# A change to a kernel

A Trainium2 kernel in Tile for eight cores. Each change is traced through the code before it is run; then its result is given, and at the end why.

## The inputs

From the reference program:

~~~python
D_MODEL = 1024
BATCH = 1
SEQ = 1024
DEPTH = 2
D_MIX = D_MODEL
GLA_HEADS = 4
GLA_WIDTH = D_MIX // 2
GLA_DV = GLA_WIDTH // GLA_HEADS
GLA_DK = GLA_DV // 2
GLA_LOWRANK = 16
GLA_TAU = 16.0
GLA_CHUNK = 64
DIL_HEADS = 4
DIL_WIDTH = D_MIX - GLA_WIDTH
DIL_HD = DIL_WIDTH // DIL_HEADS
DIL_PATTERNS = ((128, 1), (512, 4), (2048, 16))
ROPE_THETA = 10000.0
EPS = 1e-6
IN_SIZES = (GLA_HEADS * GLA_DK, GLA_HEADS * GLA_DK, GLA_WIDTH, GLA_WIDTH, GLA_LOWRANK,
            DIL_WIDTH, DIL_WIDTH, DIL_WIDTH, DIL_WIDTH)
IN_COLS = sum(IN_SIZES)
kernel_name = "hybrid_gla_dilated_parallel_heads"
_drawn_inputs = setup_float32
def setup_float32(seed: int = 0) -> dict:
    key = jax.random.key(0)
    ks = jax.random.split(key, 14)
    f = jnp.float32
    nrm = lambda k, shape, s: jax.random.normal(k, shape, f) * s
    return {
        "x": nrm(ks[0], (BATCH, SEQ, D_MODEL), 1.0),
        "c": nrm(ks[1], (BATCH, D_MODEL), 1.0),
        "w_ada": nrm(ks[2], (DEPTH, D_MODEL, 3 * D_MODEL), D_MODEL ** -0.5),
        "b_ada": nrm(ks[3], (DEPTH, 3 * D_MODEL), 0.02),
        "g_pre": 1.0 + nrm(ks[4], (DEPTH, D_MODEL), 0.02),
        "w_in": nrm(ks[5], (DEPTH, D_MODEL, IN_COLS), D_MODEL ** -0.5),
        "w_gate_up": nrm(ks[6], (DEPTH, GLA_LOWRANK, GLA_HEADS * GLA_DK), GLA_LOWRANK ** -0.5),
        "b_gate_up": nrm(ks[7], (DEPTH, GLA_HEADS * GLA_DK), 0.1),
        "g_gla": 1.0 + nrm(ks[8], (DEPTH, GLA_WIDTH), 0.02),
        "g_dil": 1.0 + nrm(ks[9], (DEPTH, DIL_WIDTH), 0.02),
        "w_out": nrm(ks[10], (DEPTH, D_MIX, D_MODEL), D_MIX ** -0.5),
        "g_post": 1.0 + nrm(ks[11], (DEPTH, D_MODEL), 0.02),
    }
def setup_float32(seed=0):
    import zlib
    import numpy as np
    out = dict(_drawn_inputs(seed))
    spreads = {}
    factors = {'g_gla': 4.886, 'g_dil': 5.12, 'g_post': 3.809}
    for name, (base, spread) in spreads.items():
        noise = np.random.default_rng([zlib.crc32(name.encode()), seed]).standard_normal(out[name].shape)
        drawn = base * np.exp(spread * noise) if base else spread * noise
        out[name] = __import__('jax').numpy.asarray(drawn.astype(out[name].dtype))
    for name, factor in factors.items():
        out[name] = (out[name] * factor).astype(out[name].dtype)
    return out
def setup_inputs():
    return {k: jnp.asarray(v).astype(jnp.bfloat16) for k, v in setup_float32(0).items()}
~~~

## The kernel

This version passes the check below. Lines that stand in the diff are not repeated here, as marked.

~~~python
import contextlib
import numpy as np
import ml_dtypes
import concourse.bass as bass
from concourse import mybir
BF = mybir.dt.bfloat16
F32 = mybir.dt.float32
ACT = mybir.ActivationFunctionType
ALU = mybir.AluOpType
AX = mybir.AxisListType
GROUPS = [list(range(8))]
EPS = 1e-6
NEG = -1e30
def input_shard_spec():
    r8 = ("core_a", "core_b", "hbm")
    return {
        "x": (None, r8, None),
        "w_ada": (None, None, r8),
        "b_ada": (None, r8),
    }
def make_tables():
    n = np.arange(128)
    u, tm = n // 64, n % 64
    same = u[:, None] == u[None, :]
    le = tm[:, None] <= tm[None, :]
    tb = (same & le) / 16.0
    te = (same & ~le) / 16.0
    ind = np.stack([(u == 0), (u == 1)], 1) / 16.0
    amask = (same & le).astype(np.float32)
    ident = np.eye(128)
    rot = np.zeros((128, 128))
    for m in range(64):
        rot[m + 64, m] = -1.0
        rot[m, m + 64] = 1.0
    ones = np.ones((128, 128))
    mean = np.full((128, 128), 1.0 / 128.0)
    q = np.arange(128)[:, None]
    k = np.arange(128)[None, :]
    own_add, own_c = [], []
    for dl in (3, 2, 1, 0):
        d = 128 * dl + q - k
        c = ((d >= 0) & (d <= 64)).astype(int) + ((d >= 0) & (d <= 256) & (d % 2 == 0)) + ((d >= 0) & (d % 8 == 0))
        own_add.append(np.where(c > 0, 0.0, NEG))
        own_c.append(c.T.astype(np.float32))
    own_c += [np.ones((128, 128)), np.ones((128, 128))]
    oth = []
    for s in range(2):
        row = []
        for dl in (1, 0):
            dist = 2 * (128 * dl + q - k) + 2 * s - 1
            row.append(np.where((dist >= 0) & (dist <= 128), 0.0, NEG))
        oth.append(np.concatenate(row, 1))
    cst = np.concatenate([tb, -tb, te, ind, amask, ident, rot, ones, mean] + own_add + own_c, 1)
    f = 10000.0 ** (-np.arange(0, 128, 2, dtype=np.float64) / 128.0)
    cs = np.zeros((2, 128, 1024))
    for par in range(2):
        ang = np.concatenate([f, f])[:, None] * (2 * np.arange(512) + par)[None, :]
        cs[par, :, :512] = np.cos(ang)
        cs[par, :, 512:] = np.sin(ang)
    b = ml_dtypes.bfloat16
    return cst.astype(b), np.stack(oth, 0).astype(b), cs.astype(b)
O_TB, O_NB, O_TE, O_IND = 0, 128, 256, 384
O_AM = 386
O_ID = O_AM + 128
O_ROT = O_ID + 128
O_ONE = O_ROT + 128
O_MEAN = O_ONE + 128
O_ADD = O_MEAN + 128
O_C = O_ADD + 512
O_END = O_C + 768
def kernel(tc, ins, outs):
    nc = tc.nc
    x_d, out_d = ins["x"], outs[0]
    cst_np, oth_np, cs_np = make_tables()
    idn_d = nc.inline_tensor(np.eye(128).astype(ml_dtypes.bfloat16), name="idn_tab")
    cst_d = nc.inline_tensor(cst_np, name="cst_tab")
    oth_d = nc.inline_tensor(oth_np, name="oth_tab")
    cs_d = nc.inline_tensor(cs_np, name="cs_tab")
    flag_d = nc.inline_tensor(np.stack([np.zeros((128, 1)), np.ones((128, 1))]).astype(np.float32), name="flag_tab")
    pid = nc.partition_id()
    s_ = pid % 2
    h_ = pid // 2
    half_ = pid // 4
    with contextlib.ExitStack() as es:
        es.enter_context(nc.allow_low_precision("bf16 compute"))
        es.enter_context(nc.allow_non_contiguous_dma("small vectors"))
        P1 = es.enter_context(tc.sbuf_pool(name="p1", bufs=1))
        P2 = es.enter_context(tc.sbuf_pool(name="p2", bufs=1))
        P3 = es.enter_context(tc.sbuf_pool(name="p3", bufs=2))
        PB = es.enter_context(tc.psum_pool(name="pb", bufs=2))
        PS = es.enter_context(tc.psum_pool(name="ps", bufs=4))
        def ps(dt=F32):
            return PS.tile([128, 512 if dt == F32 else 1024], dt, name="bank")
        def ps2():
            return PB.tile([128, 1024], F32, name="wide")
        nc.scalar.preload_act_table_set("natural_log_exp_and_others")
        modT = [P1.tile([128, 8, 3], F32, name=f"modT{l}") for l in range(2)]
        hP = [[P1.tile([128, 2, 8, 128], BF, name=f"hP{l}_{i}") for i in range(4)] for l in range(2)]
        stR = [P1.tile([64, 8, 128], BF, name=f"stR{l}") for l in range(2)]
        rg = [P1.tile([128, 8, 128], BF, name=f"rg{l}") for l in range(2)]
        rd = [P1.tile([128, 8, 64], BF, name=f"rd{l}") for l in range(2)]
# ... lines 102 to 108 stand in the diff
        csr = P1.tile([128, 2, 1024], BF, name="csr")
        oth = P1.tile([128, 256], BF, name="oth")
        flag = P1.tile([128, 1], F32, name="flag")
        W = [P1.tile([128, 8, 960], BF, name=f"W{l}") for l in range(2)]
        wlr = [P1.tile([128, 8, 16], BF, name=f"wlr{l}") for l in range(2)]
        wup = [P1.tile([16, 64], BF, name=f"wup{l}") for l in range(2)]
        bgz = [P1.tile([128, 64], BF, name=f"bgz{l}") for l in range(2)]
        wo = [P1.tile([128, 8, 1024], BF, name=f"wo{l}", tag="wo") for l in range(2)]
# ... lines 117 to 122 stand in the diff
        nc.vector.memset(dd[:, 0:1], 1.0)
        for l in range(2):
            nc.vector.memset(bgz[l][:], 0.0)
        SEG = {"q": (0, 0, 64), "k": (64, 256, 64), "v": (192, 512, 128), "z": (320, 1024, 128),
               "K": (576, 2064, 128), "Q": (448, 1552, 128), "V": (704, 2576, 128), "Z": (832, 3088, 128)}
        def load_seg(eng, l, names):
            wv = ins["w_in"][l].rearrange("(k p) c -> p k c", p=128)
            for nm in names:
                dst, off, n = SEG[nm]
                eng.dma_start(out=W[l][:, :, dst:dst + n], in_=wv[:, :, bass.ds(h_ * n + off, n)])
        def load_lr(eng, l):
            wv = ins["w_in"][l].rearrange("(k p) c -> p k c", p=128)
            eng.dma_start(out=wlr[l][:], in_=wv[:, :, 1536:1552])
# ... lines 136 to 163 stand in the diff
                load_lr(nc.sync, 1)
                load_seg(nc.sync, 1, "qkvKQzZV")
        ident = idn[:]
        onesm = cst[:, O_ONE:O_ONE + 128]
        meanm = cst[:, O_MEAN:O_MEAN + 128]
        cc = es.enter_context(tc.collective(replica_groups=GROUPS, shared_outs=shared, sems=18))
        sems = list(cc.sems)
        def bcast(dst, src, **kw):
            sem = sems.pop(0)
            inc = cc.remote_dma_broadcast_einops(dst, src, remote_sem=sem, **kw)
            cc.wait_inc(sem, inc, acquire=[dst])
        def rstd_of(ss, n, name):
            t = P2.tile([128, 1], F32, name=name + "_a")
            nc.scalar.activation(t[:], ss, ACT.Ln, scale=1.0 / n, bias=epst[:])
            o = P2.tile([128, 1], F32, name=name + "_b")
# ... lines 179 to 187 stand in the diff
        r = P1.tile([128, 8], F32, name="c_r")
# ... lines 189 to 194 stand in the diff
            for m in range(3):
                for k in range(8):
# ... lines 197 to 203 stand in the diff
            nc.vector.scalar_tensor_tensor(gs[:], mt[:, 8:16], 1.0, VT[:, 8 + 8 * l:16 + 8 * l], ALU.add, ALU.mult)
            mods[l] = (mt, gs)
# ... lines 206 to 212 stand in the diff
            for hf in range(2):
                pg = ps()
                for d in range(4):
                    nc.tensor.matmul(pg[:, d * 128:(d + 1) * 128], ggx[:, hf * 4 + d, :], ident, start=True, stop=True)
                nc.scalar.copy(ggb[:, hf * 512:(hf + 1) * 512], pg[:])
            return ggb
        def fold_gate(l):
            plr = ps(BF)
            for k in range(8):
                nc.tensor.transpose(plr[0:16, k * 128:(k + 1) * 128], wlr[l][:, k, :], ident)
            lrT = P2.tile([16, 1024], BF, name="lrT")
            nc.vector.tensor_copy(lrT[:], plr[0:16, 0:1024])
            pwz = ps()
            for k in range(8):
                nc.tensor.matmul(pwz[:, k * 64:(k + 1) * 64], lrT[:, k * 128:(k + 1) * 128], wup[l][:], start=True, stop=True)
            nc.vector.tensor_copy(W[l][:, :, 128:192], pwz[:].rearrange("p (k c) -> p k c", k=8))
        def send_h(l, xbf, rs):
            mt, gs = mods[l]
            dg = P2.tile([128, 128], BF, name="dg")
# ... lines 232 to 246 stand in the diff
            nc.scalar.activation(e[:], e[:], ACT.Ln, bias=1.0)
            r = P2.tile([128, 512], BF, name="sg_r")
            nc.scalar.activation(r[:], e[:], ACT.Exp, scale=-1.0)
            zg = P2.tile([128, 512], BF, name=name, tag=name)
            nc.vector.scalar_tensor_tensor(zg[:], pz[:], g, r[:], ALU.mult, ALU.mult)
            return zg
        def layer(l, xt, last, hook):
            w = W[l]
            def hk(k):
                return hP[l][k // 2][:, k % 2]
            def own(k):
                return hk(k).rearrange("p r (j q) -> p (r j) q", q=2)[:, :, bass.ds(s_, 1)].rearrange("p a q -> p (a q)")
# ... lines 259 to 274 stand in the diff
            nc.scalar.activation(la_a[:], pgv[:, :, 128:192], ACT.Abs)
            la_e = P2.tile([128, 4, 64], F32, name="la_e")
            nc.scalar.activation(la_e[:], la_a[:], ACT.Exp, scale=-1.0)
            la_l = P2.tile([128, 4, 64], F32, name="la_l")
# ... lines 279 to 313 stand in the diff
                nc.tensor.matmul(pcs[0:64, u * 512 + t * 128:u * 512 + (t + 1) * 128], kend[64 * u:64 * u + 64, t, :],
                                 gv[64 * u:64 * u + 64, t, :], start=True, stop=True)
            Sf = P2.tile([64, 8, 128], F32, name="Sf")
            Sb = P2.tile([64, 8, 128], BF, name="Sb")
            def cs_of(n):
                return pcs[0:64, (n % 2) * 512 + (n // 2) * 128:(n % 2) * 512 + (n // 2 + 1) * 128]
            nc.vector.tensor_copy(Sf[:, 0, :], cs_of(0))
# ... lines 321 to 328 stand in the diff
            qeT = P2.tile([64, 512], BF, name="qeT")
# ... lines 330 to 341 stand in the diff
                o = P2.tile([128, 512], BF, name=f"roped{i}")
                if i == 0:
                    nc.scalar.mul(o[:], pr[:], 128.0 ** -0.5)
                else:
# ... lines 346 to 377 stand in the diff
                q_b = qT[:, b * 128:(b + 1) * 128]
                nc.tensor.matmul(sc_[:, 512 - no:512], q_b, kO[:, 0:no], start=True, stop=False)
                nc.tensor.matmul(sc_[:, 512 - no:512], ident, cst[:, O_ADD + 512 - no:O_ADD + 512], start=False, stop=True)
                nc.tensor.matmul(sc_[:, 512:512 + nx], q_b, kX[:, no - nx:no], start=True, stop=False)
                nc.tensor.matmul(sc_[:, 512:512 + nx], ident, oth[:, 256 - nx:256], start=False, stop=True)
                nm = P3.tile([128, 1], F32, name="nm")
                nc.vector.tensor_reduce(nm[:], sc_[:, 512 - no:512 + nx], AX.X, ALU.max, negate=True)
                pr = P3.tile([128, 768], BF, name="prob")
                nc.scalar.activation(pr[:, 0:no + nx], sc_[:, 512 - no:512 + nx], ACT.Exp, bias=nm[:])
                return pr
            def weigh(b, pr):
                nch = b + 1 + (2 if b else 1)
                pt = ps(BF)
                for j in range(nch):
                    nc.tensor.transpose(pt[:, j * 128:(j + 1) * 128], pr[:, j * 128:(j + 1) * 128], ident)
                pT = P3.tile([128, 768], BF, name="pT")
                c0 = O_C + 128 * (3 - b)
                nc.vector.tensor_tensor(pT[:, 0:nch * 128], pt[:, 0:nch * 128], cst[:, c0:c0 + nch * 128], ALU.mult)
                return pT
            def pv(b, pT, pO, pD, c):
                nch = b + 1 + (2 if b else 1)
                for j in range(nch):
                    vt = vr[:, 0, j, :] if j <= b else vr[:, 1, b - (nch - 1 - j), :]
                    nc.tensor.matmul(pO[:, c:c + 128], vt, pT[:, j * 128:(j + 1) * 128], start=(j == 0), stop=(j == nch - 1))
                for j in range(nch):
                    nc.tensor.matmul(pD[:, c:c + 128], onesm, pT[:, j * 128:(j + 1) * 128], start=(j == 0), stop=(j == nch - 1))
            yd = P1.tile([128, 8, 64], BF, name=f"yd{l}", tag="yd")
            ydf = yd[:].rearrange("p a b -> p (a b)")
            def finish(b0, pOD):
                c = slice(b0 * 128, b0 * 128 + 256)
                sqd = P3.tile([128, 256], BF, name="sqd")
                nc.scalar.activation(sqd[:], pOD[:, 0:256], ACT.Square)
                ed = P3.tile([128, 256], F32, name="ed")
                nc.scalar.activation(ed[:], pOD[:, 256:512], ACT.Square, scale=EPS ** 0.5)
                pmd = ps()
                nc.tensor.matmul(pmd[:, 0:256], meanm, sqd[:], start=True, stop=True)
                ozd = P3.tile([128, 256], BF, name="ozd")
                nc.vector.tensor_tensor(ozd[:], pOD[:, 0:256], zgD[:, c], ALU.mult)
                nc.vector.tensor_tensor(ed[:], pmd[:, 0:256], ed[:], ALU.add)
                nc.scalar.activation(ed[:], ed[:], ACT.Ln)
                rzd = P3.tile([128, 256], BF, name="rzd")
                nc.scalar.activation(rzd[:], ed[:], ACT.Exp, scale=-0.5)
# ... lines 420 to 429 stand in the diff
            for n in range(1, 8):
                nc.tensor.matmul(po[:, n * 64:(n + 1) * 64], Sb[:, n - 1, :], qeT[:, n * 64:(n + 1) * 64], start=False, stop=False)
            nc.tensor.matmul(po[:], stR[l][:, bass.ds(h_ * 2, 1), :].rearrange("p a f -> p (a f)"),
                             qdT[:].rearrange("p n i -> p (n i)"), start=False, stop=True)
            sq = P2.tile([128, 512], BF, name="sq")
            nc.scalar.activation(sq[:], po[:], ACT.Square)
            oz = P2.tile([128, 512], BF, name="oz")
            nc.vector.tensor_tensor(oz[:], po[:], zgG[:], ALU.mult)
            pm = ps()
            nc.tensor.matmul(pm[:], meanm, sq[:], start=True, stop=True)
            pOD1 = ps()
            pv(3, pT3, pOD1[:, 0:256], pOD1[:, 256:512], 128)
            pT2 = weigh(2, pr2)
            pr0 = scores(0)
            rl = P2.tile([128, 512], F32, name="rl")
            nc.scalar.activation(rl[:], pm[:], ACT.Ln, bias=epst[:])
            rr = P2.tile([128, 512], BF, name="rr")
            nc.scalar.activation(rr[:], rl[:], ACT.Exp, scale=-0.5)
            yg = P1.tile([128, 2, 512], BF, name=f"yg{l}", tag="yg")
            nc.vector.tensor_tensor(yg[:, 0, :], oz[:], rr[:], ALU.mult)
            nc.vector.tensor_tensor(yg[:, 1, :], oz[:], rr[:], ALU.mult)
            bcast(rg[l][:], yg[:].rearrange("p a (t f) -> p (a t) f", t=4), rearrange="R p S f -> S p R f")
            pv(2, pT2, pOD1[:, 0:256], pOD1[:, 256:512], 0)
            pT1 = weigh(1, pr1)
            finish(2, pOD1)
            pOD0 = ps()
            pv(1, pT1, pOD0[:, 0:256], pOD0[:, 256:512], 128)
            pT0 = weigh(0, pr0)
            pv(0, pT0, pOD0[:, 0:256], pOD0[:, 256:512], 0)
            finish(0, pOD0)
            bcast(rd[l][:], yd[:], rearrange="R p S f -> S p R f")
# ... lines 461 to 488 stand in the diff
                cs = slice(hf * 512, (hf + 1) * 512)
                nc.vector.scalar_tensor_tensor(xn[:, cs], uu[:, cs], rs[:], xt[:, cs], ALU.mult, ALU.add)
# ... lines 491 to 522 stand in the diff
            eng.dma_start(out=ov[:, :, hf * 512:(hf + 1) * 512], in_=fin[hf][:])
~~~

## The check

Each version is built for the chip and then run in the instruction-level simulator with its race detector on. The run must end, and the outputs must be finite and agree with the reference within bounds. A version can fail by a data race, a semaphore race, a deadlock, NaN or inf, wrong values, a read of memory that it has not written, or a refusal by the build. The simulator fills memory that was never written with NaN and refuses most reads of bytes that still belong to an earlier tile. Tile gives a tile its slot at its first write; tiles of one tag take their slots in the order in which the code first writes them, while other ready work may be reordered; a deadlock over slots is found when the kernel is built.

## Change 1, to the kernel above

~~~diff
--- before.py
+++ after.py
@@ -102,7 +102,8 @@
         fin = [P1.tile([128, 8, 512], BF, name=f"fin{i}") for i in range(2)]
         shared = [t[:] for t in (modT + hP[0] + hP[1] + stR + rg + rd + fin)]
         xb = P1.tile([128, 1024], BF, name="xb")
-        vec = P1.tile([50, 128], BF, name="vec")
+        vecA = P1.tile([30, 128], BF, name="vecA")
+        vecB = P1.tile([20, 128], BF, name="vecB")
         idn = P1.tile([128, 128], BF, name="idn")
         wa = [P1.tile([128, 8, 384], BF, name=f"wa{l}", tag="wa") for l in range(2)]
         cst = P1.tile([128, O_END], BF, name="cst")
@@ -117,6 +118,8 @@
         gate_t = [P1.tile([128, 4], BF, name=f"gate_t{l}") for l in range(2)]
         epst = P1.tile([128, 1], F32, name="epst")
         nc.vector.memset(epst[:], EPS)
+        warm = P1.tile([128, 512], BF, name="warm")
+        nc.vector.memset(warm[:], 0.0)
         zero8 = P1.tile([64, 8], F32, name="zero8")
         nc.vector.memset(zero8[:], 0.0)
         dd = P1.tile([64, 9], F32, name="dd")
@@ -136,28 +139,31 @@
             eng.dma_start(out=wup[l][:], in_=ins["w_gate_up"][l][:, bass.ds(h_ * 64, 64)])
             eng.dma_start(out=bgz[l][0:1, :], in_=ins["b_gate_up"][l:l + 1, bass.ds(h_ * 64, 64)])
         nc.sync.dma_start(out=xb[:], in_=x_d[0])
-        nc.scalar.dma_start(out=vec[0:8, :], in_=ins["c"][0].rearrange("(k p) -> k p", p=128))
+        nc.scalar.dma_start(out=vecA[0:8, :], in_=ins["c"][0].rearrange("(k p) -> k p", p=128))
         nc.sync.dma_start(out=idn[:], in_=idn_d[:, :])
-        nc.scalar.dma_start(out=vec[8:24, :], in_=ins["g_pre"].rearrange("l (k p) -> (l k) p", p=128))
-        nc.scalar.dma_start(out=vec[40:46, :], in_=ins["b_ada"].rearrange("l (k p) -> (l k) p", p=128))
+        nc.scalar.dma_start(out=vecA[8:24, :], in_=ins["g_pre"].rearrange("l (k p) -> (l k) p", p=128))
+        nc.scalar.dma_start(out=vecA[24:30, :], in_=ins["b_ada"].rearrange("l (k p) -> (l k) p", p=128))
         nc.sync.dma_start(out=wa[0][:], in_=ins["w_ada"][0].rearrange("(k p) c -> p k c", p=128))
-        nc.sync.dma_start(out=vec[24:40, :], in_=ins["g_post"].rearrange("l (k p) -> (l k) p", p=128))
-        nc.sync.dma_start(out=vec[46:48, :], in_=ins["g_gla"][:, bass.ds(h_ * 128, 128)])
-        nc.sync.dma_start(out=vec[48:50, :], in_=ins["g_dil"][:, bass.ds(h_ * 128, 128)])
         load_lr(nc.sync, 0)
         load_seg(nc.sync, 0, "qkv")
-        def late_loads():
-            load_seg(nc.scalar, 0, "K")
-            nc.scalar.dma_start(out=cst[:, 0:O_ADD], in_=cst_d[:, 0:O_ADD])
-            load_seg(nc.scalar, 0, "Qz")
-            nc.scalar.dma_start(out=csr[:, 0, :], in_=cs_d[bass.ds(s_, 1), :, :].rearrange("a p n -> p (a n)"))
-            nc.scalar.dma_start(out=csr[:, 1, :], in_=cs_d[bass.ds(1 - s_, 1), :, :].rearrange("a p n -> p (a n)"))
-            nc.scalar.dma_start(out=flag[:], in_=flag_d[bass.ds(s_, 1), :, :].rearrange("a p n -> p (a n)"))
-            load_seg(nc.scalar, 0, "ZV")
-            nc.scalar.dma_start(out=oth[:], in_=oth_d[bass.ds(s_, 1), :, :].rearrange("a p n -> p (a n)"))
-            nc.scalar.dma_start(out=cst[:, O_ADD:O_END], in_=cst_d[:, O_ADD:O_END])
+        nc.sync.dma_start(out=vecB[0:16, :], in_=ins["g_post"].rearrange("l (k p) -> (l k) p", p=128))
+        nc.sync.dma_start(out=vecB[16:18, :], in_=ins["g_gla"][:, bass.ds(h_ * 128, 128)])
+        nc.sync.dma_start(out=vecB[18:20, :], in_=ins["g_dil"][:, bass.ds(h_ * 128, 128)])
+        def after(dst, src):
+            nc.gpsimd.tensor_copy(dst, src)
+        def late_loads(src):
+            after(W[0][0:1, 0, 320:960], src[0:1, 0:640])
+            load_seg(nc.sync, 0, "K")
+            nc.sync.dma_start(out=cst[:, 0:O_ADD], in_=cst_d[:, 0:O_ADD])
+            load_seg(nc.sync, 0, "Qz")
+            nc.sync.dma_start(out=csr[:, 0, :], in_=cs_d[bass.ds(s_, 1), :, :].rearrange("a p n -> p (a n)"))
+            nc.sync.dma_start(out=csr[:, 1, :], in_=cs_d[bass.ds(1 - s_, 1), :, :].rearrange("a p n -> p (a n)"))
+            nc.sync.dma_start(out=flag[:], in_=flag_d[bass.ds(s_, 1), :, :].rearrange("a p n -> p (a n)"))
+            load_seg(nc.sync, 0, "ZV")
+            nc.sync.dma_start(out=oth[:], in_=oth_d[bass.ds(s_, 1), :, :].rearrange("a p n -> p (a n)"))
+            nc.sync.dma_start(out=cst[:, O_ADD:O_END], in_=cst_d[:, O_ADD:O_END])
         def prefetch(l):
-            nc.sync.dma_start(out=gate_t[l][:], in_=hP[l][3][:, 1, 7, 0:4])
+            after(wo[l][0:1, 0, 0:4], hP[l][3][0:1, 1, 7, 0:4])
             nc.sync.dma_start(out=wo[l][:], in_=ins["w_out"][l].rearrange("(k p) c -> p k c", p=128))
             if l == 0:
                 nc.sync.dma_start(out=wa[1][:], in_=ins["w_ada"][1].rearrange("(k p) c -> p k c", p=128))
@@ -179,9 +185,9 @@
             nc.scalar.activation(o[:], t[:], ACT.Exp, scale=-0.5)
             return o
         pv0 = ps(BF)
-        nc.tensor.transpose(pv0[:, 0:50], vec[:], idn[0:50, 0:50])
+        nc.tensor.transpose(pv0[:, 0:30], vecA[:], idn[0:30, 0:30])
         VT = P1.tile([128, 50], F32, name="VT")
-        nc.vector.tensor_copy(VT[:], pv0[:, 0:50])
+        nc.vector.tensor_copy(VT[:, 0:30], pv0[:, 0:30])
         e = P1.tile([128, 8], F32, name="c_e")
         nc.scalar.activation(e[:], VT[:, 0:8], ACT.Exp, scale=-1.0)
         nc.scalar.activation(e[:], e[:], ACT.Ln, bias=1.0)
@@ -189,6 +195,10 @@
         nc.scalar.activation(r[:], e[:], ACT.Exp, scale=-1.0)
         sc = P1.tile([128, 8], BF, name="c_s")
         nc.vector.tensor_tensor(sc[:], VT[:, 0:8], r[:], ALU.mult)
+        def vec_late():
+            pv1 = ps(BF)
+            nc.tensor.transpose(pv1[:, 0:20], vecB[:], idn[0:20, 0:20])
+            nc.vector.tensor_copy(VT[:, 30:50], pv1[:, 0:20])
         mods = {}
         def modulation(l):
             pm = ps()
@@ -197,7 +207,7 @@
                     nc.tensor.matmul(pm[:, m:m + 1], wa[l][:, k, m * 128:(m + 1) * 128], sc[:, k:k + 1],
                                      start=(k == 0), stop=(k == 7))
             mm = P1.tile([128, 3], F32, name=f"mod_mine{l}")
-            nc.vector.tensor_tensor(mm[:], pm[:, 0:3], VT[:, 40 + 3 * l:43 + 3 * l], ALU.add)
+            nc.vector.tensor_tensor(mm[:], pm[:, 0:3], VT[:, 24 + 3 * l:27 + 3 * l], ALU.add)
             bcast(modT[l][:], mm[:], repeat="R p f -> S p R f")
             mt = modT[l][:].rearrange("p a b -> p (a b)")
             gs = P1.tile([128, 8], F32, name=f"gs{l}")
@@ -206,7 +216,7 @@
         def gate_bcast(l):
             mt = mods[l][0]
             ggc = P1.tile([128, 8], BF, name=f"ggc{l}")
-            nc.vector.tensor_tensor(ggc[:], mt[:, 16:24], VT[:, 24 + 8 * l:32 + 8 * l], ALU.mult)
+            nc.vector.tensor_tensor(ggc[:], mt[:, 16:24], VT[:, 30 + 8 * l:38 + 8 * l], ALU.mult)
             ggx = P2.tile([128, 8, 128], BF, name="ggx", tag="hn")
             nc.gpsimd.tensor_copy(ggx[:], ggc[:].unsqueeze(2).to_broadcast([128, 8, 128]))
             ggb = P1.tile([128, 1024], BF, name=f"ggb{l}", tag="ggb")
@@ -232,15 +242,21 @@
             nc.vector.tensor_scalar(dg[:], ident, rs[:], None, ALU.mult)
             hm = P1.tile([128, 8, 128], BF, name=f"hm{l}", tag="hm")
             for i in range(4):
-                pt = ps()
                 for kk in range(2):
                     k = 2 * i + kk
-                    nc.tensor.matmul(pt[:, kk * 128:(kk + 1) * 128], xbf[:, k * 128:(k + 1) * 128], dg[:], start=True, stop=True)
-                nc.scalar.activation(hm[:, 2 * i, :], pt[:, 0:128], ACT.Identity,
-                                     bias=mt[:, 2 * i:2 * i + 1], scale=gs[:, 2 * i:2 * i + 1])
-                nc.vector.tensor_scalar(hm[:, 2 * i + 1, :], pt[:, 128:256], gs[:, 2 * i + 1:2 * i + 2],
-                                        mt[:, 2 * i + 1:2 * i + 2], ALU.mult, ALU.add)
+                    pt = ps()
+                    nc.tensor.matmul(pt[:, 0:128], xbf[:, k * 128:(k + 1) * 128], dg[:], start=True, stop=True)
+                    if kk == 0:
+                        nc.scalar.activation(hm[:, k, :], pt[:, 0:128], ACT.Identity,
+                                             bias=mt[:, k:k + 1], scale=gs[:, k:k + 1])
+                    else:
+                        nc.vector.tensor_scalar(hm[:, k, :], pt[:, 0:128], gs[:, k:k + 1], mt[:, k:k + 1], ALU.mult, ALU.add)
                 bcast(hP[l][i][:], hm[:, 2 * i:2 * i + 2, :], repeat="R p k f -> S p k R f")
+            return hm
+        def keep_busy(n):
+            pw = ps()
+            for _ in range(n):
+                nc.tensor.matmul(pw[:], ident, warm[:], start=True, stop=True)
         def silu_gate(pz, g, name):
             e = P2.tile([128, 512], F32, name="sg_e")
             nc.scalar.activation(e[:], pz[:], ACT.Exp, scale=-1.0)
@@ -259,16 +275,12 @@
             pg = ps2()
             pgv = pg[:].rearrange("p (t c) -> p t c", t=4)
             gvp = ps()
-            pk = ps2()
             for k in range(8):
                 for t in range(4):
                     lh = hk(k)[:, bass.ds(4 * s_ + t, 1), :].rearrange("p a f -> p (a f)")
                     nc.tensor.matmul(pgv[:, t, 0:192], lh, w[:, k, 0:192], start=(k == 0 and t % 2 == 0), stop=False)
                     nc.tensor.matmul(gvp[:, t * 128:(t + 1) * 128], lh, w[:, k, 192:320],
                                      start=(k == 0 and t == 0), stop=(k == 7 and t == 3))
-                for hf in range(2):
-                    nc.tensor.matmul(pk[:, hf * 512:(hf + 1) * 512], w[:, k, 576:704], hk(k)[:, 4 * hf:4 * hf + 4, :],
-                                     start=(k == 0), stop=(k == 7))
             for t in range(4):
                 nc.tensor.matmul(pgv[:, t, 128:192], onesm, bgz[l][:], start=False, stop=(t % 2 == 1))
             la_a = P2.tile([128, 4, 64], F32, name="la_a")
@@ -279,35 +291,37 @@
             nc.scalar.activation(la_l[:], la_e[:], ACT.Ln, bias=1.0)
             la = P2.tile([128, 4, 64], BF, name="la")
             nc.vector.scalar_tensor_tensor(la[:], pgv[:, :, 128:192], 0.0, la_l[:], ALU.min, ALU.subtract)
-            kb = P2.tile([128, 2, 512], BF, name="kb")
-            pkv = pk[:].rearrange("p (a q) -> p a q", q=2)
-            for rel, par in ((0, s_), (1, 1 - s_)):
-                nc.scalar.copy(kb[:, rel, :], pkv[:, :, bass.ds(par, 1)].rearrange("p a q -> p (a q)"))
-            pq = ps()
-            for k in range(8):
-                nc.tensor.matmul(pq[:], w[:, k, 448:576], own(k), start=(k == 0), stop=(k == 7))
-            pe = ps2()
-            for i, o in enumerate((O_TB, O_NB, O_TE)):
-                nc.tensor.matmul(pe[:, i * 256:(i + 1) * 256], cst[:, o:o + 128], la[:].rearrange("p t c -> p (t c)"),
-                                 start=True, stop=True)
-            E = P2.tile([128, 3, 4, 64], F32, name="E")
-            nc.scalar.activation(E[:].rearrange("p i t c -> p (i t c)"), pe[:, 0:768], ACT.Exp)
-            pbl = ps()
-            for t in range(4):
-                nc.tensor.matmul(pbl[0:64, 2 * t:2 * t + 2], la[:, t, :], cst[:, O_IND:O_IND + 2], start=True, stop=True)
-            nc.scalar.activation(dd[:, 1:9], pbl[0:64, 0:8], ACT.Exp)
             gv = P2.tile([128, 4, 128], BF, name="gv")
             nc.vector.tensor_copy(gv[:].rearrange("p t c -> p (t c)"), gvp[:])
+            pk = ps2()
+            for hf in range(2):
+                for k in range(8):
+                    nc.tensor.matmul(pk[:, hf * 512:(hf + 1) * 512], w[:, k, 576:704], hk(k)[:, 4 * hf:4 * hf + 4, :],
+                                     start=(k == 0), stop=(k == 7))
+            pe0 = ps()
+            for i, o in enumerate((O_TB, O_NB)):
+                nc.tensor.matmul(pe0[:, i * 256:(i + 1) * 256], cst[:, o:o + 128], la[:].rearrange("p t c -> p (t c)"),
+                                 start=True, stop=True)
+            pe1 = ps()
+            nc.tensor.matmul(pe1[:, 0:256], cst[:, O_TE:O_TE + 128], la[:].rearrange("p t c -> p (t c)"), start=True, stop=True)
+            for t in range(4):
+                nc.tensor.matmul(pe1[0:64, 256 + 2 * t:258 + 2 * t], la[:, t, :], cst[:, O_IND:O_IND + 2], start=True, stop=True)
+            E = P2.tile([128, 3, 4, 64], F32, name="E")
+            nc.scalar.activation(E[:, 2].rearrange("p t c -> p (t c)"), pe1[:, 0:256], ACT.Exp)
+            nc.scalar.activation(E[:, 0:2].rearrange("p i t c -> p (i t c)"), pe0[:], ACT.Exp)
+            nc.scalar.activation(dd[:, 1:9], pe1[0:64, 256:264], ACT.Exp)
             kend = P2.tile([128, 4, 64], BF, name="kend")
             nc.vector.tensor_tensor(kend[:], pgv[:, :, 64:128], E[:, 2], ALU.mult)
             qke = P2.tile([128, 4, 2, 64], BF, name="qke")
             nc.vector.tensor_tensor(qke[:], pgv[:, :, 0:128].rearrange("p t (i c) -> p t i c", i=2),
                                     E[:, 0:2].rearrange("p i t c -> p t i c"), ALU.mult)
-            qb = P2.tile([128, 512], BF, name="qb")
-            nc.scalar.copy(qb[:], pq[:])
-            pzg = ps()
+            pq = ps()
             for k in range(8):
-                nc.tensor.matmul(pzg[:], w[:, k, 320:448], hk(k)[:, bass.ds(4 * s_, 4), :], start=(k == 0), stop=(k == 7))
+                nc.tensor.matmul(pq[:], w[:, k, 448:576], own(k), start=(k == 0), stop=(k == 7))
+            kb = P2.tile([128, 2, 512], BF, name="kb")
+            pkv = pk[:].rearrange("p (a q) -> p a q", q=2)
+            for rel, par in ((0, s_), (1, 1 - s_)):
+                nc.scalar.copy(kb[:, rel, :], pkv[:, :, bass.ds(par, 1)].rearrange("p a q -> p (a q)"))
             pcs = ps2()
             for n in range(8):
                 t, u = n // 2, n % 2
@@ -321,8 +335,8 @@
             for n in range(1, 8):
                 o = Sb[:, 7, :] if n == 7 else Sf[:, n, :]
                 nc.vector.scalar_tensor_tensor(o, Sf[:, n - 1, :], dd[:, n + 1:n + 2], cs_of(n), ALU.mult, ALU.add)
+            bcast(stR[l][:], Sb[:, 7, :], repeat="R p f -> S p R f")
             nc.gpsimd.tensor_copy(Sb[:, 0:7, :], Sf[:, 0:7, :])
-            bcast(stR[l][:], Sb[:, 7, :], repeat="R p f -> S p R f")
             ptq = ps(BF)
             for t in range(4):
                 nc.tensor.transpose(ptq[:, t * 128:(t + 1) * 128], qke[:, t].rearrange("p i c -> p (i c)"), ident)
@@ -330,12 +344,20 @@
             nc.scalar.mul(qeT[:], ptq[0:64, 0:512], 0.125)
             keT = P2.tile([64, 512], BF, name="keT")
             nc.vector.tensor_copy(keT[:], ptq[64:128, 0:512])
-            roped = []
-            for i, (src, rel) in enumerate(((qb[:], 0), (kb[:, 0, :], 0), (kb[:, 1, :], 1))):
-                ra = P3.tile([128, 512], BF, name="ra")
-                rc = P3.tile([128, 512], BF, name="rc")
+            qb = P2.tile([128, 512], BF, name="qb")
+            nc.scalar.copy(qb[:], pq[:])
+            rin = []
+            for src, rel in ((qb[:], 0), (kb[:, 0, :], 0), (kb[:, 1, :], 1)):
+                ra = P3.tile([128, 512], BF, name="ra", bufs=3)
+                rc = P3.tile([128, 512], BF, name="rc", bufs=3)
                 nc.vector.tensor_tensor(ra[:], src, csr[:, rel, 0:512], ALU.mult)
                 nc.vector.tensor_tensor(rc[:], src, csr[:, rel, 512:1024], ALU.mult)
+                rin.append((ra, rc))
+            pzg = ps()
+            for k in range(8):
+                nc.tensor.matmul(pzg[:], w[:, k, 320:448], hk(k)[:, bass.ds(4 * s_, 4), :], start=(k == 0), stop=(k == 7))
+            roped = []
+            for i, (ra, rc) in enumerate(rin):
                 pr = ps()
                 nc.tensor.matmul(pr[:], ident, ra[:], start=True, stop=False)
                 nc.tensor.matmul(pr[:], cst[:, O_ROT:O_ROT + 128], rc[:], start=False, stop=True)
@@ -346,32 +368,13 @@
                     nc.scalar.copy(o[:], pr[:])
                 roped.append(o)
             qT, kO, kX = roped
+            pA = ps()
+            for t in range(4):
+                nc.tensor.matmul(pA[:, t * 128:(t + 1) * 128], keT[:, t * 128:(t + 1) * 128], qeT[:, t * 128:(t + 1) * 128], start=True, stop=True)
             zgG = silu_gate(pzg, VT[:, 46 + l:47 + l], "zgG")
             pzd = ps()
             for k in range(8):
                 nc.tensor.matmul(pzd[:], w[:, k, 832:960], own(k), start=(k == 0), stop=(k == 7))
-            pA = ps()
-            for t in range(4):
-                nc.tensor.matmul(pA[:, t * 128:(t + 1) * 128], keT[:, t * 128:(t + 1) * 128], qeT[:, t * 128:(t + 1) * 128], start=True, stop=True)
-            AT = P2.tile([128, 4, 128], BF, name="AT")
-            nc.vector.tensor_tensor(AT[:], pA[:].rearrange("p (t i) -> p t i", t=4),
-                                    cst[:, O_AM:O_AM + 128].unsqueeze(1).to_broadcast([128, 4, 128]), ALU.mult)
-            D = P2.tile([64, 8], F32, name="D")
-            nc.vector.tensor_tensor_scan(D[:], dd[:, 0:8], zero8[:], flag[0:64, :], ALU.mult, ALU.add)
-            qdT = P2.tile([64, 8, 64], BF, name="qdT")
-            nc.vector.tensor_tensor(qdT[:], qeT[:].rearrange("p (n i) -> p n i", n=8),
-                                    D[:].unsqueeze(2).to_broadcast([64, 8, 64]), ALU.mult)
-            pv_ = ps2()
-            for j in range(8):
-                b, p = j // 2, j % 2
-                for k in range(8):
-                    lh = hk(k)[:, 2 * b:2 * b + 2, :].rearrange("p r (j q) -> p (r j) q", q=2)[:, :, p]
-                    nc.tensor.matmul(pv_[:, j * 128:(j + 1) * 128], lh, w[:, k, 704:832], start=(k == 0), stop=(k == 7))
-            vr = P2.tile([128, 2, 4, 128], BF, name="vr")
-            vv = pv_[:].rearrange("p (b q f) -> p b q f", b=4, q=2)
-            def v_evac():
-                for rel, par in ((0, s_), (1, 1 - s_)):
-                    nc.vector.tensor_copy(vr[:, rel], vv[:, :, bass.ds(par, 1), :].rearrange("p b q f -> p (b q) f"))
             def scores(b):
                 no, nx = 128 * (b + 1), (256 if b else 128)
                 sc_ = ps2()
@@ -420,10 +423,29 @@
                 nc.vector.tensor_tensor(ydf[:, c], ozd[:], rzd[:], ALU.mult)
             pr3 = scores(3)
             pr2 = scores(2)
-            v_evac()
+            zgD = silu_gate(pzd, VT[:, 48 + l:49 + l], "zgD")
+            AT = P2.tile([128, 4, 128], BF, name="AT")
+            nc.vector.tensor_tensor(AT[:], pA[:].rearrange("p (t i) -> p t i", t=4),
+                                    cst[:, O_AM:O_AM + 128].unsqueeze(1).to_broadcast([128, 4, 128]), ALU.mult)
+            D = P2.tile([64, 8], F32, name="D")
+            nc.vector.tensor_tensor_scan(D[:], dd[:, 0:8], zero8[:], flag[0:64, :], ALU.mult, ALU.add)
+            qdT = P2.tile([64, 8, 64], BF, name="qdT")
+            nc.gpsimd.tensor_tensor(qdT[:], qeT[:].rearrange("p (n i) -> p n i", n=8),
+                                    D[:].unsqueeze(2).to_broadcast([64, 8, 64]), ALU.mult)
+            vr = P2.tile([128, 2, 4, 128], BF, name="vr")
+            for bp in range(2):
+                pv_ = ps()
+                for j in range(4):
+                    b, p = 2 * bp + j // 2, j % 2
+                    for k in range(8):
+                        lh = hk(k)[:, 2 * b:2 * b + 2, :].rearrange("p r (j q) -> p (r j) q", q=2)[:, :, p]
+                        nc.tensor.matmul(pv_[:, j * 128:(j + 1) * 128], lh, w[:, k, 704:832], start=(k == 0), stop=(k == 7))
+                vv = pv_[:].rearrange("p (b q f) -> p b q f", b=2, q=2)
+                for rel, par in ((0, s_), (1, 1 - s_)):
+                    nc.vector.tensor_copy(vr[:, rel, 2 * bp:2 * bp + 2, :],
+                                          vv[:, :, bass.ds(par, 1), :].rearrange("p b q f -> p (b q) f"))
             pT3 = weigh(3, pr3)
             pr1 = scores(1)
-            zgD = silu_gate(pzd, VT[:, 48 + l:49 + l], "zgD")
             po = ps()
             for t in range(4):
                 nc.tensor.matmul(po[:, t * 128:(t + 1) * 128], gv[:, t, :], AT[:, t, :], start=(t == 0), stop=False)
@@ -461,28 +483,32 @@
             hook()
             ggb = gate_bcast(l)
             yT = P1.tile([128, 4, 128], BF, name=f"yT{l}", tag="yT")
-            pout = ps2()
+            po2 = [ps() for _ in range(2)]
             for e in range(4):
                 lh = rg[l][:, bass.ds(2 * e + half_, 1), :].rearrange("p a f -> p (a f)")
                 for hf in range(2):
-                    nc.tensor.matmul(pout[:, hf * 512:(hf + 1) * 512], lh, wo[l][:, e, hf * 512:(hf + 1) * 512],
-                                     start=(e == 0), stop=False)
+                    nc.tensor.matmul(po2[hf][:], lh, wo[l][:, e, hf * 512:(hf + 1) * 512], start=(e == 0), stop=False)
             for h in range(4):
                 nc.vector.tensor_copy(yT[:, h, :].rearrange("p (j q) -> p q j", q=2), rd[l][:, 2 * h:2 * h + 2, :])
             for hf in range(2):
                 for h in range(4):
-                    nc.tensor.matmul(pout[:, hf * 512:(hf + 1) * 512], yT[:, h, :], wo[l][:, 4 + h, hf * 512:(hf + 1) * 512],
-                                     start=False, stop=(h == 3))
+                    nc.tensor.matmul(po2[hf][:], yT[:, h, :], wo[l][:, 4 + h, hf * 512:(hf + 1) * 512], start=False, stop=(h == 3))
+            def rstd2(s2, name):
+                b0 = P2.tile([128, 1], F32, name=name + "_c")
+                nc.vector.tensor_scalar(b0[:], s2[:, 0:1], 1.0 / 1024.0, EPS, ALU.mult, ALU.add)
+                t = P2.tile([128, 1], F32, name=name + "_a")
+                nc.scalar.activation(t[:], s2[:, 1:2], ACT.Ln, scale=1.0 / 1024.0, bias=b0[:])
+                o = P2.tile([128, 1], F32, name=name + "_b")
+                nc.scalar.activation(o[:], t[:], ACT.Exp, scale=-0.5)
+                return o
             s2 = P2.tile([128, 2], F32, name="s2")
-            junk = P2.tile([128, 512], BF, name="junk")
             uu = P2.tile([128, 1024], F32, name="uu")
             for hf in range(2):
                 cs = slice(hf * 512, (hf + 1) * 512)
-                nc.scalar.activation(junk[:], pout[:, cs], ACT.Square, accum_out=s2[:, hf:hf + 1])
-                nc.vector.tensor_tensor(uu[:, cs], pout[:, cs], ggb[:, cs], ALU.mult)
-            s1 = P2.tile([128, 1], F32, name="s1")
-            nc.vector.tensor_tensor(s1[:], s2[:, 0:1], s2[:, 1:2], ALU.add)
-            rs = rstd_of(s1[:], 1024.0, "post")
+                junk = P3.tile([128, 512], BF, name="junk")
+                nc.scalar.activation(junk[:], po2[hf][:], ACT.Square, accum_out=s2[:, hf:hf + 1])
+                nc.vector.tensor_tensor(uu[:, cs], po2[hf][:], ggb[:, cs], ALU.mult)
+            rs = rstd2(s2, "post")
             xn = P1.tile([128, 1024], BF, name=f"xn{l}", tag="xn")
             sx2 = P2.tile([128, 2], F32, name="sx2")
             for hf in range(2):
@@ -491,32 +517,40 @@
                 if last:
                     bcast(fin[hf][:], xn[:, cs], repeat="R p f -> S p R f")
                 else:
+                    junk = P3.tile([128, 512], BF, name="junk")
                     nc.scalar.activation(junk[:], xn[:, cs], ACT.Square, accum_out=sx2[:, hf:hf + 1])
             if last:
                 return None
-            sn = P2.tile([128, 1], F32, name="sn")
-            nc.vector.tensor_tensor(sn[:], sx2[:, 0:1], sx2[:, 1:2], ALU.add)
-            rs2 = rstd_of(sn[:], 1024.0, "pre")
+            keep_busy(6)
+            rs2 = rstd2(sx2, "pre")
             send_h(l + 1, xn, rs2)
+            keep_busy(10)
             x1 = P1.tile([128, 1024], F32, name="x1")
             nc.gpsimd.tensor_tensor(x1[:], uu[:], rs[:].to_broadcast([128, 1024]), ALU.mult)
             nc.gpsimd.tensor_tensor(x1[:], x1[:], xt, ALU.add)
             return x1
-        ss0 = P1.tile([128, 1], F32, name="ss0")
+        ss0 = P1.tile([128, 2], F32, name="ss0")
         junk0 = P2.tile([128, 1024], BF, name="junk0", tag="hn")
-        nc.scalar.activation(junk0[:], xb[:], ACT.Square, accum_out=ss0[:])
-        rs0 = rstd_of(ss0[:], 1024.0, "pre")
+        nc.scalar.activation(junk0[:, 0:512], xb[:, 0:512], ACT.Square, accum_out=ss0[:, 0:1])
+        nc.vector.scalar_tensor_tensor(junk0[:, 512:1024], xb[:, 512:1024], 1.0, xb[:, 512:1024], ALU.mult, ALU.mult,
+                                       accum_out=ss0[:, 1:2])
+        ss1 = P1.tile([128, 1], F32, name="ss1")
+        nc.vector.tensor_tensor(ss1[:], ss0[:, 0:1], ss0[:, 1:2], ALU.add)
+        rs0 = rstd_of(ss1[:], 1024.0, "pre")
         modulation(0)
-        send_h(0, xb, rs0)
-        late_loads()
+        hm = send_h(0, xb, rs0)
+        late_loads(hm[:].rearrange("p a b -> p (a b)")[:, 384:1024])
         fold_gate(0)
+        keep_busy(8)
         prefetch(0)
         def hook0():
+            vec_late()
             modulation(1)
             fold_gate(1)
-        x1 = layer(0, xb[:], False, hook0)
-        prefetch(1)
-        layer(1, x1[:], True, lambda: None)
+        with tc.manual_schedule(engines={mybir.EngineType.PE}):
+            x1 = layer(0, xb[:], False, hook0)
+            prefetch(1)
+            layer(1, x1[:], True, lambda: None)
         ov = out_d[0].rearrange("(r p) d -> p r d", p=128)
         for hf in range(2):
             eng = nc.sync if hf == 0 else nc.scalar
~~~

### Trace

1. The diff, hunk by hunk.
 - `vec` [50,128] becomes `vecA` [30,128] and `vecB` [20,128].
 - `warm` [128,512] is added and zeroed.
 - Loads are reordered. `late_loads(src)` and `prefetch` start with a GpSimd copy, and the late loads move to the sync queue.
 - `VT` [128,50] is now written in two parts: columns 0:30 at once, and 30:50 inside `vec_late`.
 - `b_ada` is read at columns 24.., `g_post` at 30...
 - `send_h` uses one `bank` tile per chunk and returns `hm`. `keep_busy` is new.
 - In `layer`, `pk` moves after the gate work, `pe` splits into `pe0` and `pe1`, and `pbl` folds into `pe1`. `pq`, `kb`, `pzg`, `qb` and the `stR` broadcast move. `ra`/`rc` take `bufs=3`.
 - `pA`, `AT`, `D`, `qdT`, `vr` and `zgD` move. `pv_` becomes two `bank` tiles, and `qdT` goes to GpSimd.
 - `pout` becomes `po2[0..1]`. `rstd2` replaces a sum plus `rstd_of`, and `junk` moves to P3.
 - `ss0` gets two columns. `hook0` calls `vec_late`, and both layers run under a PE manual schedule.

2. Column map of `VT`.
 - `vecA` rows are 0:8 `c`, 8:24 `g_pre`, 24:30 `b_ada`. `vecB` rows are 0:16 `g_post`, 16:18 `g_gla`, 18:20 `g_dil`, landing at 30:46, 46:48 and 48:50.
 - `24 + 3 * l:27 + 3 * l` gives 24:27 and 27:30. `30 + 8 * l:38 + 8 * l` gives 30:38 and 38:46.
 - `46 + l` and `48 + l` keep their places. The numbers agree.
 - Both transposes have even widths (30 and 20) and identity slices that match their row counts.

3. Who writes `VT[:, 30:50]` before its first read?
 - The only writer is `nc.vector.tensor_copy(VT[:, 30:50], pv1[:, 0:20])` in `vec_late`. The only call of it is the first line of `hook0`.
 - `hook0` is passed to `layer(0, xb[:], False, hook0)`. Inside `layer` the only call is `hook()`, standing just before `ggb = gate_bcast(l)`, after `finish(0, pOD0)` and the `rd` broadcast.
 - The gate reads `VT[:, 30:38]` after that call, so `g_post` is covered.
 - `zgG = silu_gate(pzg, VT[:, 46 + l:47 + l], "zgG")` stands much earlier, before `scores(3)`. With l = 0 it reads column 46. The read happens at once in `nc.vector.scalar_tensor_tensor(zg[:], pz[:], g, r[:], ALU.mult, ALU.mult)`.
 - `zgD = silu_gate(pzd, VT[:, 48 + l:49 + l], "zgD")` reads column 48, also before `hook()`.

4. Could scheduling put the write first?
 - Dependencies follow the order in which the code issues accesses. Column 46 is read first and written later, so the edge is write-after-read and the copy waits for the read.
 - `pv1` is traced inside the manually scheduled PE stream, after the `po`, `pOD1` and `pOD0` matmuls. No order that keeps the dependencies puts the write ahead.
 - In the old code `VT[:]` was written whole, from all 50 rows, before `layer`; that coverage is what the change lost.
 - `VT` is a P1 tile with a single slot, written only in columns 0:30 at that point. Columns 46 and 48 are bytes nothing has written, holding the NaN fill on all 128 partitions.
 - Layer 1 reads columns 47 and 49 after the hook, so only layer 0 is hit. The NaN would go on through `oz`, `yg`, `rg`, `po2` and `xn`.

5. Does a slot cycle come earlier, at the build? PSUM has two `wide` slots (4 banks) and four `bank` slots (4 banks), with PE in code order.
 - `wide`: `pg`, `pk`, then `pcs` waits for `pg`. Its readers `kend` and `qke` need `pe0`/`pe1`, which PE issues before `pcs`.
 - `scores(3)` waits for `pk`, read by the `kb` copies, whose matmuls are earlier. `scores(2)` waits for `pcs`, read by the state updates. `scores(1)` waits for the `prob` exp of `scores(3)`.
 - `bank`: `gvp`, `pe0`, `pe1`, `pq`, then `ptq` after the `gv` copy. Then come `pzg`, three `pr`, `pA`, `pzd` and two `pv_`.
 - When `pv_` comes, `pzg`, `pA` and `pzd` may still be held. Their readers (`zgG`, `AT`, `zgD`) need only ACT and DVE work and earlier matmuls, and precede `pv_` in the code.
 - Later, `pOD1` stays live across `weigh(2)`, `weigh(1)` and `pmd`, while their tiles free after the `pT` products and the `ed` add. At the end, `po2` takes two of the four, and the two `gate_bcast` tiles, evacuated by ACT copies, fit beside it.
 - `pw` in `keep_busy` has no reader and frees after its matmuls. No cycle appears.

6. PSUM accumulation.
 - `pe1[0:64, 256 + 2t:...]` starts groups in a bank holding the finished `pe1[:, 0:256]`. The Trainium skill's PSUM page says a starting matmul clears bits and not data, and nothing accumulates there afterwards.
 - In each `pv_` tile the groups j = 0..3 run one after another, each over k = 0..7, so no two are open together.
 - `pk` puts hf 0 and 1 in separate banks.
 - `po2[hf]` has one group per bank, started at e = 0 and closed at h = 3.

7. Legality of new operands.
 - The GpSimd copies read `hm` and `hP` and write `W` and `wo`, all SBUF. `src[0:1, 0:640]` matches 320:960, 640 elements each.
 - GpSimd `qdT` reads `qeT` and `D`, both SBUF, so the ban on PSUM is kept.
 - Each `after` write is followed by DMAs over the same bytes, a tracked write-after-write. `gate_t` is now never accessed.

8. Remaining arithmetic.
 - `rstd2` forms s0/1024 + EPS as bias and adds s1/1024, the same mean.
 - `vr[:, rel, 2 * bp:2 * bp + 2, :]` covers blocks 0,1 then 2,3, and `b = 2 * bp + j // 2` agrees.
 - `ss0` columns come from ACT and DVE halves and are summed in `ss1`.
 - Broadcasts: 2 `modT` + 8 `hP` + 2 `stR` + 2 `rg` + 2 `rd` + 2 `fin` = 18, which equals `sems=18`.
 - SBUF growth is a few KiB (`warm`, `ra`/`rc`, `junk`).

9. Weighing. One fault stands, on every schedule: layer 0 reads `VT` columns 46 and 48 before `vec_late` writes 30:50. The read of unwritten bytes comes first, and NaN in the outputs would be its consequence. No build refusal or slot cycle was found ahead of it. The forecast is a failure through a read of memory never written, with NaN as the other way the same fault could be reported.

Verdict before the run: it reads memory that it has not written, or goes out of bounds (chance of passing: 3 in 100).

### Result

The version read memory that it had not written, or went out of bounds.

~~~text
concourse.bass_interp.WorkerFailure: Worker process crashed during simulation: 1 (exit code 1), 2 (exit code 1), 3 (exit code 1), 4 (exit code 1), 5 (exit code 1), 6 (exit code 1), 7 (exit code 1), 8 (exit code 1)
Worker 1 raised RuntimeError: Attempt to read data for sbuf tensor VT_187 (id: 48) accessed memory that's uninitialized
(The other workers' errors are in this exception's `raised`, and on stderr.)
~~~

## Trying a fix

Step 3 already found this fault: `VT` in the message is the tile whose columns 46 and 48 layer 0 reads at `zgG` and `zgD` before `hook()`. The line at fault is `vec_late()` in `hook0`; it must precede `layer(0, ...)`.

~~~diff
--- before.py
+++ after.py
@@ -543,7 +543,7 @@
         fold_gate(0)
         keep_busy(8)
+        vec_late()
         prefetch(0)
         def hook0():
-            vec_late()
             modulation(1)
             fold_gate(1)
~~~

`VT[:, 30:50]` is now written before either layer reads it, while the split loads and the early transpose of 30 rows stay. `pv1` is one more `bank` tile ahead of the layers, read only by its copy, so it frees without later work; the three `vecB` loads depend on nothing later. The remaining risk is a second fault in the reordered layer that the first one hid. Chance of passing: 87 in 100.

The patched version passed the check.

The pass confirms that, with `vec_late()` called before both layers, the check finds no read of unwritten bytes and no second fault; the patched version was not run on a chip. The patch cures the fault. It gives up deferring the second transpose past layer 0's attention work; the split loads stay. The cause's "it must precede `layer(0, ...)`" is too strong: a call inside `layer`, before `zgG` when l = 0, would also come before both reads.

## Why change 1 failed

The deciding rule is the check's own: a VectorE instruction may not read an operand's bytes before they are written. Before the change, `nc.vector.tensor_copy(VT[:], pv0[:, 0:50])` filled every column ahead of both layers, and that protected the gate reads. A chip would be harmed too (not run): by the code, layer 0's gates would be multiplied by whatever those bytes held instead of `g_gla` and `g_dil`.

The trace in hindsight. Steps 3 and 4 decided it, and both hold: the sole call of `vec_late` against the gate reads, then the write-after-read order that keeps the late write from going first. The failing run shows that the read is met before any NaN is reported and that the build refused nothing ahead of it, as step 5 had worked out for the slots. The pass of the patched version shows, as far as the check reaches, that no slot deadlock, race, space refusal or wrong value stood behind the first fault.

Recounted: 30 + 20 = 50 columns, and 2 + 8 + 2 + 2 + 2 + 2 = 18 broadcasts. Step 8's "a few KiB" left the space total unformed.

To carry over. When one load and evacuation of a shared vector tile is split into an early and a late part, list every column read and check that the late part is called before the first read of its columns, including reads inside a layer that runs before its hook.
